# A change to a kernel

A Trainium2 kernel in raw Bass. Each change is traced through the code before it is run; then its result is given, and at the end why.

## The inputs

From the reference program:

~~~python
D_MODEL = 2048
BATCH = 1
SEQ = 256
DEPTH = 1
MIX_WIDTH = D_MODEL
RWKV_HEAD_DIM = 64
RWKV_WIDTH = MIX_WIDTH // 2
RWKV_HEADS = RWKV_WIDTH // RWKV_HEAD_DIM
DECAY_LORA = 64
AAA_LORA = 64
GATE_LORA = 160
DIFF_HEAD_DIM = 64
DIFF_V_DIM = 2 * DIFF_HEAD_DIM
DIFF_WIDTH = MIX_WIDTH // 2
DIFF_HEADS = DIFF_WIDTH // DIFF_V_DIM
DIFF_QK_WIDTH = 2 * DIFF_HEADS * DIFF_HEAD_DIM
Q_BLOCK = 128
ROPE_THETA = 10000.0
D_FF = ((8 * D_MODEL // 3 + 255) // 256) * 256
N_BRANCHES = 2
NORM_EPS = 1e-6
RWKV_GN_EPS = 64e-5
SUBLN_EPS = 1e-5
RWKV_SEG_SIZES = (RWKV_WIDTH, RWKV_WIDTH, RWKV_WIDTH, DECAY_LORA, DECAY_LORA, AAA_LORA, AAA_LORA, GATE_LORA)
RWKV_COLS = sum(RWKV_SEG_SIZES)
DIFF_COLS = 2 * DIFF_QK_WIDTH + DIFF_WIDTH
GATE_COLS = N_BRANCHES * D_MODEL
IN_COLS = RWKV_COLS + DIFF_COLS + GATE_COLS
kernel_name = 'hybrid_rwkv7_diffattn_macaron_encoder'
~~~

The reference program's inputs, by name, type and shape:

~~~text
x: float32 [1, 256, 2048]
ffn1_pre_g: float32 [1, 2048]
ffn1_w_gu: float32 [1, 2048, 11264]
ffn1_w_down: float32 [1, 5632, 2048]
ffn1_post_g: float32 [1, 2048]
mix_pre_g: float32 [1, 2048]
w_in: float32 [1, 2048, 10656]
mu_prev: float32 [1, 3488]
mu_next: float32 [1, 3488]
w0: float32 [1, 2, 1024]
w_up: float32 [1, 2, 64, 1024]
a0: float32 [1, 2, 1024]
a_up: float32 [1, 2, 64, 1024]
g_up: float32 [1, 160, 1024]
k_k: float32 [1, 1024]
k_a: float32 [1, 1024]
r_k: float32 [1, 16, 64]
gn_w: float32 [1, 1024]
gn_b: float32 [1, 1024]
lambda_q1: float32 [1, 64]
lambda_k1: float32 [1, 64]
lambda_q2: float32 [1, 64]
lambda_k2: float32 [1, 64]
subln_g: float32 [1, 128]
w_branch_a: float32 [1, 1024, 2048]
w_branch_b: float32 [1, 1024, 2048]
w_out: float32 [1, 2048, 2048]
mix_post_g: float32 [1, 2048]
ffn2_pre_g: float32 [1, 2048]
ffn2_w_gu: float32 [1, 2048, 11264]
ffn2_w_down: float32 [1, 5632, 2048]
ffn2_post_g: float32 [1, 2048]
~~~

## The kernel

This version passes the check below. Parts that the changes do not touch are left out, as marked.

~~~python
import math
from contextlib import ExitStack
import numpy as np
import concourse.bass as bass
from concourse import mybir
F32 = mybir.dt.float32
F32R = mybir.dt.float32r
ALU = mybir.AluOpType
ACT = mybir.ActivationFunctionType
AX = mybir.AxisListType
P = 128
D = 2048
T = 256
NT = T // P
KB = D // P
FF = ((8 * D // 3 + 255) // 256) * 256
CW = 512
# ... lines 18 to 21 left out
NPAIR = 8
# ... lines 23 to 26 left out
RCOLS = 3 * RW + 4 * LORA + GLORA
DCOLS = 3 * 1024
NBLK = -(-RCOLS // P)
C = 64
NC_ = T // C
NM = 2 * NPAIR
# ... lines 33 to 37 left out
QSLOTS = 1 + NM * 3 * NC_ + 2 * NC_
# ... lines 39 to 44 left out
R_F1, R_MIX, R_F2, R_MUP, R_MUN, R_W0 = 0, 16, 32, 48, 76, 104
# ... lines 46 to 66 left out
def layer(nc, a, out):
# ... lines 68 to 83 left out
    class Pass:
# ... lines 85 to 94 left out
        def uses(self, i, u):
            return (self.q0 + i * self.unroll + u) // 2 if isinstance(i, int) else \
                i * (self.unroll // 2) + (self.q0 + u) // 2
        def pair(self, u):
            return (self.q0 + u) % 2
# ... lines 100 to 107 left out
        ps = []
# ... lines 109 to 114 left out
    p_rw = Pass(6, 8, 2, CW, lambda i, u, j: rows_cols(wi, 0, j, (2 * i + u) * CW, CW))
    p_rw7 = Pass(1, 8, 1, RCOLS - 6 * CW, lambda i, u, j: rows_cols(wi, 0, j, 6 * CW, RCOLS - 6 * CW))
    p_dif = Pass(6, 8, 2, CW, lambda i, u, j: rows_cols(wi, 0, j, RCOLS + (2 * i + u) * CW, CW))
    p_gate = Pass(8, 8, 2, CW, lambda i, u, j: rows_cols(wi, 0, j, RCOLS + DCOLS + (2 * i + u) * CW, CW))
    p_br = Pass(8, 4, 2, CW, lambda i, u, j: rows_cols((w_branch_a[0], w_branch_b[0])[u], 0, j, i * CW, CW))
    p_out = Pass(4, 8, 2, CW, lambda i, u, j: rows_cols(w_out[0], 0, j, (2 * i + u) * CW, CW))
    ffn2 = make_ffn(ffn[1])
    passes = [p for g in ffn1 for p in g] + [p_rw, p_rw7, p_dif, p_gate, p_br, p_out] + [p for g in ffn2 for p in g]
# ... lines 123 to 126 left out
    gate_dram = scratch("gate_dram", (T, 2 * D))
# ... lines 128 to 130 left out
    n_dram = scratch("n_dram", (2, NM, NC_, C, C))
    z_dram = scratch("z_dram", (2, NM, NC_, C, C))
    ctx = ExitStack()
    with ctx:
# ... lines 135 to 138 left out
        ps = ctx.enter_context(nc.psum_tensor("ps", [P, 8, 512], F32))
# ... lines 140 to 149 left out
        headsum = kc[:, K_HEAD:K_MN]
        def room(*names):
            scope = ExitStack()
            tiles = [sb(scope, *n) for n in names]
            return scope, tiles
        def ffn_room(tag):
            return room(("h" + tag, [P, NT, D]), ("f" + tag, [P, NT, D]),
                        ("hthi" + tag, [P, 24, T], F32R), ("htlo" + tag, [P, 24, T], F32R),
                        ("sg" + tag, [P, NT, CW]), ("hm" + tag, [P, NT, CW]), ("gain" + tag, [P, D]))
        s1, F1 = ffn_room("1")
        vrows = F1[1]
        s1.close()
        s_proj, (proj, ybuf, vst, lgd, gupa, gupb, sqb, s16, gst, selt1) = room(
            ("proj", [P, NT, NBLK * P]), ("ybuf", [P, 2, T + 2]), ("vst", [P, 2, T]),
# ... lines 164 to 166 left out
        s_q, (q, beta, pend) = room(("q", [P, QSLOTS, C]), ("beta", [P, NM, T]), ("pend", [P, NM, NC_]))
        s_rk, (rr, kr, kkn, wup, aup, lwa) = room(
            ("rr", [P, NPAIR, T]), ("kr", [P, NPAIR, T]), ("kkn", [P, NPAIR, T]),
            ("wup", [P, RW]), ("aup", [P, RW]), ("lwa", [P, 2, T]))
        bst, vb1 = (q[:, QSLOTS - 8 + 4 * i:QSLOTS - 4 + 4 * i, :].rearrange("p c t -> p (c t)") for i in range(2))
        s_e, (dst_a, tz, ie, eie, ld, aa, kd, kds, nst) = room(
            ("dst_a", [P, 2, NT, CW]), ("tz", [P, 2, T]), ("ie", [P, 2, T]), ("eie", [P, 3, T]), ("ld", [P, T]), ("aa", [P, T]), ("kd", [P, T]),
# ... lines 174 to 180 stand in the diff
            ("wt", [P, 2, NC_, 2 * C]), ("gh", [P, 2, 2 * NC_, 2 * C]), ("sv", [P, 2, NC_, 2 * C]), ("ik", [P, NC_, 2 * C]), ("oc", [P, NPAIR, T]))
        s_r.close()
        s_q.close()
        s_y, (ythi, ytlo) = room(("ythi", [P, 16, T], F32R), ("ytlo", [P, 16, T], F32R))
        s_qkv, (qk, va, pa, pb) = room(("qk", [P, NT, 2 * RW]), ("va", [P, NT, RW]), ("pa", [P, RW]), ("pb", [P, RW]))
        s_n, (osq, o16, selt2, bo, gg) = room(
            ("osq", [P, 2, T]), ("o16", [NH, 4, T]), ("selt2", [NH, NPAIR * P]), ("bo", [P, NPAIR, T]), ("gg", [P, NPAIR, T]))
        s_n.close()
        s_t, (ra, rb, qt_, kt_, lamv, lamb, mx, su, pex, am, amt, ov, oj, os_) = room(
# ... lines 190 to 195 left out
        s_m, (gbuf, mg, mt) = room(("gbuf", [P, 2, 2, NT, CW]), ("mg", [P, NT, D]), ("mt", [P, NT, CW]))
        s_m.close()
        s_y.close()
        s2, F2 = ffn_room("2")
# ... lines 200 to 204 left out
        pair_free = [sem("pair_free0"), sem("pair_free1")]
# ... lines 206 to 213 left out
        st_out = [sem("st_out0"), sem("st_out1")]
# ... lines 215 to 220 left out
        za_mm, za_act, ex_in, ex_out, aa_ready, ra_ready, q_ready = (
            sem(n) for n in ("za_mm", "za_act", "ex_in", "ex_out", "aa_ready", "ra_ready", "q_ready"))
        bon_in, bon_mm, bon_st, bon_out, v1_in = (sem(n) for n in ("bon_in", "bon_mm", "bon_st", "bon_out", "v1_in"))
        n_mm, n_st, z_in, z_done, z_out, zs_in = (sem(n) for n in ("n_mm", "n_st", "z_in", "z_done", "z_out", "zs_in"))
        n_out = [sem("n_out0"), sem("n_out1")]
# ... lines 226 to 247 left out
        def slot_of(p, u, j):
            return (p.n0 + u * p.slots + j) % RING
        def walk(eng, p, slot, hooks=(), carried=(), skip=0):
            def turn(i, first):
# ... lines 252 to 276 left out
        def filler(steps):
            def fill(k):
                for _ in range(k):
                    next(steps, None)
# ... lines 281 to 293 left out
        def _(sp):
# ... lines 295 to 312 left out
        def _(act):
# ... lines 314 to 318 left out
            def split_hi(p):
                def slot(n, i, u, j):
                    s = slot_of(p, u, j)
                    k = p.n0 + u * p.slots + j
                    act.wait_ge(landed[s], i * (16 * p.unroll * p.slots // RING) + 16 * (k // RING + 1))
# ... lines 324 to 327 left out
            def ahead(p):
                for k in range(RING):
                    split_hi(p)(p.n0 + k, 0, 0, k)
            def sum_squares(nth, e, src, junk):
                for t in range(NT):
                    nc.scalar.activation(junk, src[:, t, :], ACT.Square,
                                         accum_out=sm[:, 6 * e + t:6 * e + t + 1]).then_inc(ss_ready, 1)
                    if t + 1 < NT:
                        act.wait_ge(ss_ready, NT * nth + t + 1)
            def transposed_hi(e, col):
                for k in range(KB):
# ... lines 339 to 342 left out
                    else:
                        nc.scalar.activation(uhi[:, k, :], bank, ACT.Identity,
                                             scale=vec[:, col + k:col + k + 1]).then_inc(ut_hi, 1)
            def chunk_squares(p, nth, F):
                def fn(i, u):
                    c = 2 * i + u
                    act.wait_ge(pair_free[p.pair(u)], p.uses(i, u) + 1)
                    if not (isinstance(c, int) and 4 * nth + c == 0):
                        act.wait_ge(fs_ready, 4 * nth + c)
# ... lines 352 to 356 left out
            def feed_forward(w, F, groups, e, pre_split):
                h, f, hthi, htlo, sg, hm, gain = F
                def group(g, gu, dn, carried):
                    f0, f1 = FF_GROUPS[g]
                    fb = w * FFC + f0
                    def silu(i):
                        if not (isinstance(i, int) and gu.uses(i, 1) == 0):
                            act.wait_ge(pair_free[gu.pair(1)], gu.uses(i, 1))
# ... lines 365 to 368 left out
                        last.then_inc(pair_free[gu.pair(0)], 1)
# ... lines 370 to 385 left out
            act.dma_start(F1[0][:, :, :], x[0].rearrange("(t p) d -> p t d", p=P)).then_inc(x_in, 16)
            ahead(passes[0])
            act.wait_ge(x_in, 16)
            junk1 = F1[2][:, 0:8, :].rearrange("p k t -> p (k t)")
            junk2 = F2[2][:, 0:8, :].rearrange("p k t -> p (k t)")
# ... lines 391 to 394 left out
            sum_squares(0, 0, F1[0], junk1)
            act.wait_ge(rstd_ready, 1)
            feed_forward(0, F1, ffn1, 0, True)
            ahead(p_rw)
            transposed_hi(1, R_MIX)
            sum_squares(1, 2, F1[0], junk1)
            act.wait_ge(rstd_ready, 3)
            def to_proj(p, c0):
                def fn(i, u):
                    act.wait_ge(slots_used, p.end(i, u))
                    for t in range(NT):
                        last = nc.scalar.activation(proj[:, t, bass.ds((p.unroll * i + u) * CW + c0, p.width)],
                                                    ps[:, 2 * p.pair(u) + t, 0:p.width], ACT.Identity, scale=rstd(2, t))
                    last.then_inc(pair_free[p.pair(u)], 1)
                return fn
            def to_stage(p, tile, func, before):
                def fn(i, u):
                    act.wait_ge(slots_used, p.end(i, u))
                    b = p.pair(u)
                    if not (isinstance(i, int) and i + before == 0):
                        act.wait_ge(st_out[b], 16 * i + 16 * before)
                    for t in range(NT):
                        last = nc.scalar.activation(tile[:, b, t, :], ps[:, 2 * b + t, :], func, scale=rstd(2, t))
                    last.then_inc(pair_free[b], 1)
                return fn
            act.wait_ge(h_saved, 16)
            carried = walk(act, p_rw, split_hi(p_rw), each_chunk(p_rw, to_proj(p_rw, 0)), (), skip=RING)
            carried = walk(act, p_rw7, split_hi(p_rw7), each_chunk(p_rw7, to_proj(p_rw7, 6 * CW)), carried)
            for _, fn in carried:
                fn()
            dif_out = to_stage(p_dif, dst_a, ACT.Identity, 0)
            first_gates = [lambda k=k: split_hi(p_gate)(p_gate.n0 + k, 0, 0, k) for k in range(RING)]
            fill = filler(in_steps(p_dif, split_hi(p_dif), each_chunk(p_dif, dif_out),
                                   first_gates[:-1] + [lambda: (first_gates[-1](), dif_out(2, 1))]))
            fill(LEAD + BEFORE_SHIFT)
            for n in range(NBLK):
# ... lines 431 to 435 left out
                fill(IN_SHIFT[n % 2])
# ... lines 437 to 441 left out
            for b in range(NPAIR):
# ... lines 443 to 448 left out
                fill(IN_KK[b % 2])
            act.wait_ge(kk_max, 1)
            nc.scalar.activation(s16[:, 1, :], s16[:, 0, :], ACT.Sqrt).then_inc(kk_sqrt, 1)
            for b in range(NPAIR):
# ... lines 453 to 455 left out
                nc.scalar.activation(gst[:, b % 2, :], ps[:, 4 + b % 2, 0:T], ACT.Copy).then_inc(g_st, 1)
                fill(IN_G[b % 2])
# ... lines 458 to 463 stand in the diff
                if m:
                    act.wait_ge(aa_ready, m)
                for w, col in ((0, D_W0), (1, D_A0)):
                    last = nc.scalar.activation(tz[:, w, :], ps[:, 4 + m % 2, w * T:(w + 1) * T], ACT.Tanh, scale=0.5,
                                                bias=vecd[:, col + 8 * d + b:col + 8 * d + b + 1])
                last.then_inc(za_act, 1)
                act.wait_ge(ex_in, m + 1)
                if m:
                    act.wait_ge(q_ready, m)
                    act.wait_ge(ra_ready, 2 * m)
# ... lines 474 to 479 stand in the diff
                fn()
            ahead(p_br)
            act.wait_ge(zs_in, 32)
            for b in range(2):
                act.wait_ge(st_out[b], 16 * 7)
# ... lines 485 to 496 left out
            for m in range(NM):
                if m + 1 < NM:
# ... lines 499 to 551 left out
            ahead(p_out)
            transposed_hi(2, None)
            for _, fn in walk(act, p_out, split_hi(p_out), each_chunk(p_out, chunk_squares(p_out, 1, F2)), (), skip=RING):
                fn()
            ahead(ffn2[0][0])
            transposed_hi(3, R_F2)
            sum_squares(2, 4, F2[0], junk2)
            act.wait_ge(rstd_ready, 5)
            feed_forward(1, F2, ffn2, 4, True)
        @block.vector
        def _(dve):
# ... lines 563 to 568 left out
            def split_lo(p):
                def slot(n, i, u, j):
                    s = slot_of(p, u, j)
                    dve.wait_ge(hi_ready, n + 1)
                    V.tensor_tensor(wlo[:, s, :, 0:p.width], raw[:, s, :, 0:p.width],
                                    whi[:, s, :, 0:p.width].bitcast(F32), ALU.subtract).then_inc(lo_ready, 1)
                return slot
            def ahead(p):
                for k in range(RING):
                    split_lo(p)(p.n0 + k, 0, 0, k)
            def mean_square(nth, e):
                dve.wait_ge(ss_ready, NT * (nth + 1))
                V.tensor_scalar(sm[:, MS[e]], sm[:, SS[e]], 1.0 / D, EPS, ALU.mult, ALU.add).then_inc(ms_ready, 1)
            def times_gain(p, nth, F):
                def fn(i, u):
                    c = 2 * i + u
                    dve.wait_ge(fs_ready, 4 * nth + c + 1)
                    dve.wait_ge(gain_in, 16 * (nth + 1))
                    f = F[1][:, :, bass.ds(c * CW, CW)]
                    V.tensor_tensor(f, f, F[6][:, bass.ds(c * CW, CW)].unsqueeze(1).broadcast_to((P, NT, CW)),
                                    ALU.mult).then_inc(fg_ready, 1)
                return fn
# ... lines 591 to 598 stand in the diff
                        V.tensor_tensor(ulo[:, k, :], bank, hi, ALU.subtract).then_inc(ut_lo, 1)
# ... lines 600 to 612 stand in the diff
                    for t in range(NT):
                        hc = h[:, t, c * CW:(c + 1) * CW]
                        V.scalar_tensor_tensor(out=hc, in0=f[:, t, c * CW:(c + 1) * CW], scalar=rstd(e, t), in1=hc,
                                               op0=ALU.mult, op1=ALU.add).then_inc(h_ready, 1)
            def feed_forward(w, F, groups, e):
                h, f, hthi, htlo, sg, hm, gain = F
                def group(g, gu, dn, carried):
                    f0, f1 = FF_GROUPS[g]
                    fb = w * FFC + f0
                    def times_up(i):
                        dve.wait_ge(pair_free[gu.pair(0)], gu.uses(i, 0) + 1)
                        dve.wait_ge(slots_used, gu.end(i, 1))
                        for t in range(NT):
                            last = V.scalar_tensor_tensor(out=hm[:, t, :], in0=ps[:, 2 * gu.pair(1) + t, :],
                                                          scalar=rstd(e, t), in1=sg[:, t, :], op0=ALU.mult, op1=ALU.mult)
                        last.then_inc(pair_free[gu.pair(1)], 1)
# ... lines 629 to 635 left out
                    def to_f(i, u):
                        dve.wait_ge(slots_used, dn.end(i, u))
                        for t in range(NT):
                            dst, src = f[:, t, bass.ds((2 * i + u) * CW, CW)], ps[:, 2 * dn.pair(u) + t, :]
                            last = V.tensor_tensor(dst, dst, src, ALU.add) if g else V.tensor_copy(dst, src)
                        last.then_inc(pair_free[dn.pair(u)], 1)
                    carried = walk(dve, gu, split_lo(gu), [(3, 1, times_up), (9, 1, h_lo)], carried,
                                   skip=RING if g == 0 else 0)
                    carried = walk(dve, dn, split_lo(dn), each_chunk(dn, to_f) + (gain_hooks(dn, 2 * w, F) if g else []), carried)
# ... lines 645 to 650 left out
            ahead(passes[0])
# ... lines 652 to 658 left out
            V.tensor_scalar(vecd[:, 60:68], vec[:, R_KA:R_KA + 8], 0.5, None, ALU.mult)
            V.tensor_scalar(vecd[:, 68:76], vec[:, R_KA:R_KA + 8], -0.5, 1.0, ALU.mult, ALU.add)
            V.tensor_scalar(vecd[:, 76:77], vec[:, R_SUB:R_SUB + 1], 1.0 - LAM_INIT, None, ALU.mult).then_inc(vec_ready, 1)
# ... lines 662 to 670 stand in the diff
            fill = filler(in_steps(p_dif, split_lo(p_dif), [],
                                   [lambda k=k: split_lo(p_gate)(p_gate.n0 + k, 0, 0, k) for k in range(RING)]))
            fill(LEAD + BEFORE_SHIFT)
# ... lines 674 to 677 left out
            for n, j in enumerate(BLOCKS):
# ... lines 679 to 691 left out
                fill(IN_SHIFT[n % 2])
# ... lines 693 to 695 left out
            fill(sum(IN_KK) * NPAIR // 2)
# ... lines 697 to 700 left out
            fill(sum(IN_G) * NPAIR // 2)
# ... lines 702 to 711 left out
            def n_evac(m):
                dve.wait_ge(n_mm, m + 1)
                if m >= 2:
                    dve.wait_ge(n_out[m % 2], 32 * (m // 2))
                V.tensor_tensor(nst[:, m % 2, :, :], ps[:, 6 + m % 2, 0:T].rearrange("p (c t) -> p c t", c=NC_),
                                kc[:, K_MN:K_M1].unsqueeze(1).broadcast_to((P, NC_, C)), ALU.mult).then_inc(n_st, 1)
            def bonus(b):
                dve.wait_ge(bon_mm, b + 1)
# ... lines 720 to 726 stand in the diff
                r_, k_, kk_ = rr[:, b, sgn], kr[:, b, sgn], kkn[:, b, sgn]
                dve.wait_ge(za_act, m + 1)
                link(V.tensor_scalar(ld[:, :], tz[:, 0, :], -0.5 * DECAY, -0.5 * DECAY, ALU.mult, ALU.add))
# ... lines 730 to 741 left out
                if d == 0:
                    if b:
                        dve.wait_ge(bon_mm, b)
                    link(V.tensor_copy(kds[:, :], kd[:, :]))
                else:
                    link(V.tensor_tensor(kds[:, :], kds[:, :], kd[:, ::-1], ALU.add))
                    V.scalar_tensor_tensor(out=kds[:, :], in0=kds[:, :], scalar=vec[:, R_RK + b:R_RK + b + 1],
# ... lines 749 to 755 left out
                V.tensor_copy(pend[:, m, :], ch(eie[:, 0, :])[:, :, C - 1]).then_inc(q_ready, 1)
                if m:
                    n_evac(m - 1)
# ... lines 759 to 768 stand in the diff
                    link(V.memset(ones, 1.0))
                    return
                if s >= C - 1:
                    return
                n = C - 1 - s
                prod = zt[:, 0:s * n].rearrange("p (c t) -> p c t", c=s)
                rest = z[:, 0:s, s + 1:C]
                link(V.tensor_tensor(prod, z[:, 0:s, s:s + 1].broadcast_to((P, s, n)),
                                     z[:, s:s + 1, s + 1:C].broadcast_to((P, s, n)), ALU.mult))
                if s == C - 2:
# ... lines 779 to 788 stand in the diff
            V.memset(sv[0:C, 1, 0, :], 0.0).then_inc(sv_zero, 1)
            def ends(m):
                if m >= 2:
                    dve.wait_ge(gh_mm, 2 * (m - 1))
                at = 1 + 3 * NC_ * NM + NC_ * (m % 2)
# ... lines 794 to 818 left out
                    V.tensor_copy(oc[:, b, :], src).then_inc(o_ready, 1)
            for m in range(2):
# ... lines 821 to 826 stand in the diff
                    masked_ab(m + 2)
                to_oc(m)
                dve.wait_ge(o_ready, m + 1)
                if m + 1 < NM:
# ... lines 831 to 854 left out
            for t in range(NT):
# ... lines 856 to 864 left out
            def maps(g):
                for v2 in range(2):
# ... lines 867 to 873 left out
                    pair = mx[:, 2 * v2:2 * v2 + 2, :]
                    V.tensor_scalar(pair, pair, -0.125, None, ALU.mult).then_inc(mx_ready, 1)
                for v2 in range(2):
# ... lines 877 to 879 left out
                    pair = su[:, 2 * v2:2 * v2 + 2, :]
                    link(V.reciprocal(pair, pair))
                    link(V.tensor_tensor(pair[:, :, 1], pair[:, :, 1], lamb[:, 5:6].broadcast_to((P, 2)), ALU.mult))
# ... lines 883 to 905 left out
            def merge_a(i, u=0):
                dve.wait_ge(slots_used, p_br.end(i, 0))
                dve.wait_ge(gt_in[i % 2], 32 * (i // 2 + 1))
                for t in range(NT):
                    last = V.tensor_tensor(mg[:, t, i * CW:(i + 1) * CW], ps[:, 2 * p_br.pair(0) + t, :],
                                           gbuf[:, i % 2, 0, t, :], ALU.mult)
                last.then_inc(pair_free[p_br.pair(0)], 1)
            def merge_b(i, u=1):
                dve.wait_ge(slots_used, p_br.end(i, 1))
                for t in range(NT):
                    last = V.tensor_tensor(mt[:, t, :], ps[:, 2 * p_br.pair(1) + t, :], gbuf[:, i % 2, 1, t, :], ALU.mult)
                last.then_inc(pair_free[p_br.pair(1)], 1)
                dve.wait_ge(pair_free[p_br.pair(1)], p_br.uses(i, 1) + 1)
# ... lines 919 to 921 left out
            for i in range(4):
                for k in range(8):
                    if i or k >= RING:
                        split_lo(p_br)(p_br.n0 + 8 * i + k, 0, 2 * i + k // 4, k % 4)
# ... lines 926 to 930 left out
            ahead(p_out)
            transposed_lo(2, None)
            def out_to_f(i, u):
                dve.wait_ge(slots_used, p_out.end(i, u))
                for t in range(NT):
                    last = V.tensor_copy(F2[1][:, t, bass.ds((2 * i + u) * CW, CW)], ps[:, 2 * p_out.pair(u) + t, :])
                last.then_inc(pair_free[p_out.pair(u)], 1)
# ... lines 938 to 946 stand in the diff
            post_norm(5, 2, F2, 0.5)
        @block.tensor
        def _(pe):
            mm = nc.tensor.matmul
            def product(p, hi, lo, ready=None):
                def slot(n, i, u, j):
                    s = slot_of(p, u, j)
                    first = isinstance(i, int) and i == 0 and u == 0
                    if first and ready is not None:
                        ready(j)
                    if j == 0 and not (isinstance(i, int) and p.uses(i, u) == 0):
                        pe.wait_ge(pair_free[p.pair(u)], p.uses(i, u))
                    pe.wait_ge(lo_ready, n + 1)
                    for k in range(SB):
                        a, b = hi(u, SB * j + k), lo(u, SB * j + k)
                        for t in range(NT):
                            o = ps[:, 2 * p.pair(u) + t, 0:p.width]
                            at, bt = a[:, t * P:(t + 1) * P], b[:, t * P:(t + 1) * P]
                            w_, l_ = whi[:, s, k, 0:p.width], wlo[:, s, k, 0:p.width]
                            mm(o, at, w_, start=(j == 0 and k == 0), stop=False)
                            mm(o, at, l_, start=False, stop=False)
                            last = mm(o, bt, w_, start=False, stop=(j == p.slots - 1 and k == SB - 1))
                    last.then_inc(slots_used, 1)
                return slot
            def from_u(p, e):
                return product(p, lambda u, k: uhi[:, k, :], lambda u, k: ulo[:, k, :],
                               (lambda j: pe.wait_ge(ut_lo, ut_base(e) + SB * (j + 1))) if e is not None else None)
            def transpose_u(e, src, nth):
                for k in range(KB):
                    if nth and k % (CW // P) == 0:
                        pe.wait_ge(h_ready, H_PARTS * (nth - 1) + NT * (k // (CW // P) + 1))
                    if k >= 4:
                        pe.wait_ge(ut_lo, ut_base(e) + k - 3)
                    for t in range(NT):
                        last = nc.tensor.transpose(ps[:, 4 + k % 4, t * P:(t + 1) * P], src[:, t, k * P:(k + 1) * P], ident)
                    last.then_inc(ut_done, 1)
            def feed_forward(w, F, groups, e):
                h, f, hthi, htlo, sg, hm, gain = F
                def group(g, gu, dn, carried):
                    f0, f1 = FF_GROUPS[g]
                    fb = w * FFC + f0
                    def turn_h(i):
                        pe.wait_ge(pair_free[gu.pair(1)], gu.uses(i, 1) + 1)
                        if not (isinstance(i, int) and fb + i == 0):
                            pe.wait_ge(ht_lo, 2 * (fb + i))
                        for b in range(2):
                            for k in range(2):
                                for t in range(NT):
# ... lines 995 to 998 left out
                    def h_ready_(j):
                        if j == 0:
                            pe.wait_ge(ht_lo, 2 * (fb + f1 - f0 - 1))
                        if j == dn.slots - 2:
# ... lines 1003 to 1016 left out
            transpose_u(0, F1[0], 0)
            feed_forward(0, F1, ffn1, 0)
            transpose_u(1, F1[0], 1)
            for p in (p_rw, p_rw7):
                walk(pe, p, from_u(p, 1 if p is p_rw else None))
            fill = filler(in_steps(p_dif, from_u(p_dif, None), [], []))
            fill(BEFORE_SHIFT)
            pe.wait_ge(pair_free[p_rw7.pair(0)], p_rw7.uses(0, 0) + 1)
            pe.wait_ge(pair_free[p_rw.pair(1)], p_rw.uses(2, 1) + 1)
            for n, j in enumerate(BLOCKS):
# ... lines 1027 to 1029 left out
                for t in range(NT):
                    last = nc.tensor.transpose(ps[0:w, 4 + n % 4, t * P:(t + 1) * P], proj[:, t, j * P:j * P + w], ident)
                last.then_inc(sh_t, 1)
                fill(IN_SHIFT[n % 2])
            for b in range(NPAIR):
                pe.wait_ge(kk_sq, b + 1)
                mm(ps[0:NH, 6, 0:T], kc[:, K_SEL + NH * b:K_SEL + NH * (b + 1)], sqb[:, b % 2, :],
                   start=(b == 0), stop=(b == NPAIR - 1)).then_inc(kk_sum, 1)
                fill(IN_KK[b % 2])
            pe.wait_ge(gd_ready, 1)
            pe.wait_ge(par_in, 16 * 5)
            for b in range(NPAIR):
# ... lines 1042 to 1044 left out
                mm(o, gupa[:, b * P:(b + 1) * P], lgd[:, 0, :], start=True, stop=False)
                mm(o, gupb[:, b * P:(b + 1) * P], lgd[0:32, 1, :], start=False, stop=True).then_inc(g_mm, 1)
                fill(IN_G[b % 2])
            pe.wait_ge(kk_rec, 1)
            for b in range(NPAIR):
                if b >= 2:
                    pe.wait_ge(kk_ready, b - 1)
                mm(ps[:, 6 + b % 2, 0:T], selt1[:, b * P:(b + 1) * P], s16[:, 0, :], start=True, stop=True).then_inc(kk_bc, 1)
            def low_rank(m):
# ... lines 1054 to 1061 stand in the diff
                mm(ps[:, 4 + m % 2, T:2 * T], aup[rows, b * P:(b + 1) * P], lwa[rows, 1, sgn],
                   start=True, stop=True).then_inc(za_mm, 1)
            def n_products(m):
                pe.wait_ge(q_ready, m + 1)
# ... lines 1066 to 1071 stand in the diff
                    for h in range(2):
                        r = slice(C * h, C * (h + 1))
                        last = mm(ps[r, 6 + m % 2, c * C:(c + 1) * C], beta[r, m, c * C:(c + 1) * C],
# ... lines 1075 to 1080 left out
            for m in range(NM):
                fill(IN_CHUNKS[m % 2])
                n_products(m)
# ... lines 1084 to 1091 stand in the diff
            pe.wait_ge(zs_in, 32)
            for b in range(2):
                pe.wait_ge(pair_free[b], (p_gate.q0 + 8 - b + 1) // 2)
            def alpha_beta(m, c):
# ... lines 1096 to 1100 left out
                dd = 1 + 3 * NC_ * NM + NC_ * (m % 2) + c
                for h in range(2):
                    r = slice(C * h, C * (h + 1))
                    o = ps[r, c // 2, (c % 2) * 4 * C:(c % 2 + 1) * 4 * C]
                    mm(o[:, 0:2 * C], beta[r, m, c * C:(c + 1) * C], q[r, at:dd + 1:dd - at, :], start=True, stop=True)
                    last = mm(o[:, 2 * C:4 * C], q[r, at + 2, :], q[r, 0:at + 2:at + 1, :], start=True, stop=True)
                if c % 2:
                    last.then_inc(ab_mm, 1)
            def values_t(m):
# ... lines 1110 to 1117 left out
                for c in range(NC_):
                    last = mm(ps[C:P, 2, c * P:(c + 1) * P], vt[:, c * C:(c + 1) * C], ident, start=True, stop=True)
                last.then_inc(vt_mm, 1)
            def w_products(m):
# ... lines 1122 to 1124 left out
                for c in range(NC_):
                    for h in range(2):
                        r = slice(C * h, C * (h + 1))
                        last = mm(ps[r, 3, c * P:(c + 1) * P], zs[r, NC_ * m + c, :], mb[r, m % 2, c, 2 * C:4 * C],
                                  start=True, stop=True)
                last.then_inc(w_mm, 1)
            def gh_products(m):
# ... lines 1132 to 1135 left out
                for c in range(NC_):
                    at = 1 + 3 * (NC_ * m + c)
                    dd = 1 + 3 * NC_ * NM + NC_ * (m % 2) + c
                    for h in range(2):
                        r = slice(C * h, C * (h + 1))
                        o = ps[:, 4 + h, c * P:(c + 1) * P]
                        mm(o, wt[r, m % 2, c, :], mb[r, m % 2, c, 0:2 * C], start=True, stop=False)
                        last = mm(o, ik[r, c, :], q[r, at:dd + 1:dd - at, :], start=False, stop=True)
                        if c == NC_ - 1:
                            last.then_inc(gh_mm, 1)
            def recur(m, c):
# ... lines 1147 to 1154 left out
                if c < NC_ - 1:
                    for h in range(2):
                        last = mm(ps[0:C, 6, h * C:(h + 1) * C], gh[:, m % 2, NC_ * h + c, C:2 * C],
                                  sv[:, m % 2, c, h * C:(h + 1) * C], start=True, stop=True)
                    last.then_inc(s_mm, 1)
                for h in range(2):
                    last = mm(ps[C * h:C * (h + 1), 7, c * C:(c + 1) * C], sv[:, m % 2, c, h * C:(h + 1) * C],
# ... lines 1162 to 1181 left out
            pe.wait_ge(ab_ready, 2 * NM)
            pe.wait_ge(o_ready, NM)
# ... lines 1184 to 1189 left out
            for b in range(NPAIR):
                if b >= 4:
                    pe.wait_ge(gn_cent, b - 3)
                mm(ps[:, 4 + b % 4, 0:T], selt2[:, b * P:(b + 1) * P], o16[:, 0, :], start=True, stop=True).then_inc(gn_bc, 1)
# ... lines 1194 to 1198 left out
            for b in range(NPAIR):
                if b >= 4:
                    pe.wait_ge(ya_y, b - 3)
                mm(ps[:, 4 + b % 4, 0:T], selt2[:, b * P:(b + 1) * P], o16[:, 3, :], start=True, stop=True).then_inc(gn_bc2, 1)
            pe.wait_ge(ya_y, NPAIR)
            pe.wait_ge(roped, 2 * NT)
            pe.wait_ge(k_roped, 2 * NT)
# ... lines 1206 to 1265 left out
            transpose_u(3, F2[0], 2)
            feed_forward(1, F2, ffn2, 3)
        @block.gpsimd
        def _(pool):
# ... lines 1270 to 1278 left out
            def gain(F, g):
                pool.dma_start(F[6][:, :], g.partition_broadcast(P)).then_inc(gain_in, 16)
# ... lines 1281 to 1286 left out
            gain(F1, ffn[0][3][0])
# ... lines 1288 to 1290 left out
            pool.dma_start(h_dram.rearrange("(t p) d -> p t d", p=P), F1[0][:, :, :]).then_inc(h_saved, 16)
# ... lines 1292 to 1296 left out
            def store_chunk(c):
                b = p_dif.pair(c % 2)
                pool.wait_ge(pair_free[b], p_dif.uses(c // 2, c % 2) + 1)
                pool.dma_start(dif_dram[:, c * CW:(c + 1) * CW].rearrange("(t p) n -> p t n", p=P),
                               dst_a[:, b, :, :]).then_inc(st_out[b], 16)
            def stores():
                for n in range(p_dif.chunks * p_dif.slots):
                    if n and n % p_dif.slots == 0:
                        store_chunk(n // p_dif.slots - 1)
                    yield
            fill = filler(stores())
            fill(BEFORE_SHIFT + (NBLK - NPAIR) // 2 * sum(IN_SHIFT))
            for b in range(NPAIR):
                pool.wait_ge(shifted, NBLK - NPAIR + b + 1)
                pool.dma_start(v_dram[b], vst[:, b % 2, :]).then_inc((v_out0, v_out1)[b % 2], 16)
                fill(IN_SHIFT[b % 2])
            fill(sum(IN_KK) * NPAIR // 2)
            for b in range(NPAIR):
                pool.wait_ge(g_st, b + 1)
                pool.dma_start(g_dram[b], gst[:, b % 2, :]).then_inc(g_out[b % 2], 16)
                fill(IN_G[b % 2])
            pool.wait_ge(v_out0, 16 * 4)
            pool.wait_ge(v_out1, 16 * 4)
# ... lines 1320 to 1330 stand in the diff
                    if b:
                        pool.wait_ge(bon_st, b)
                    pool.dma_start(vb1[:, :], v_dram[b]).then_inc(v1_in, 16)
                sgn = slice(None, None, -1) if d else slice(None)
                s0 = 1 + 3 * NC_ * m
                qv = q[:, s0:s0 + 3 * NC_, :].rearrange("p (c w) t -> p c w t", w=3)
                ch = lambda a: a.rearrange("p (c t) -> p c t", c=NC_)
# ... lines 1338 to 1351 stand in the diff
            pool.wait_ge(n_out[1], 32 * (NM // 2))
# ... lines 1353 to 1374 stand in the diff
                    pool.wait_ge(gh_mm, 2 * m)
                at = 1 + 3 * NC_ * m
# ... lines 1377 to 1391 left out
            kappas(NM - 1)
            pool.wait_ge(gh_mm, 2 * NM)
# ... lines 1394 to 1400 left out
            for t in range(NT):
# ... lines 1402 to 1411 left out
            gates = gate_dram.rearrange("(t p) (w n) -> p w t n", p=P, w=2)
# ... lines 1413 to 1419 left out
            pool.dma_start(F2[0][:, :, :], h_dram.rearrange("(t p) d -> p t d", p=P)).then_inc(h_back, 16)
            gain(F2, mix_post_g[0])
# ... lines 1422 to 1424 left out
            gain(F2, ffn[1][3][0])
            inverse_norm(5)
            for c in range(D // CW):
                cols = slice(c * CW, (c + 1) * CW)
                pool.wait_ge(h_ready, 2 * H_PARTS + NT * (c + 1))
                pool.dma_start(out[0].rearrange("(t p) d -> p t d", p=P)[:, :, cols], F2[0][:, :, cols]).then_inc(out_done, 16)
# ... lines 1431 to 1449 left out
~~~

## The check

Each version is built for the chip and then run in the instruction-level simulator with its race detector on. The run must end, and the outputs must be finite and agree with the reference within bounds. A version can fail by a data race, a semaphore race, a deadlock, NaN or inf, wrong values, a read of memory that it has not written, or a refusal by the build. The simulator fills memory that was never written with NaN and refuses most reads of bytes that still belong to an earlier tile.

## Change 1, to the kernel above

~~~diff
--- before.py
+++ after.py
@@ -174,7 +174,8 @@
             ("kds", [P, T]), ("nst", [P, 2, NC_, C]))
         s_e.close()
         s_rk.close()
-        s_z, (z, zt, gst_g) = room(("z", [P, C, C]), ("zt", [P, 32 * 32]), ("gst_g", [P, 2, NT, CW]))
+        s_z, (z, zt, _, gst_g) = room(("z", [P, C, C]), ("zt", [P, 32 * 32]), ("z_gap", [P, 24 * 256]),
+                                      ("gst_g", [P, 2, NT, CW]))
         s_z.close()
         s_r, (zs, vb, vrev, mb, wt, gh, sv, ik, oc) = room(
             ("zs", [P, NM * NC_, C]), ("vb", [P, T]), ("vrev", [P, T]), ("mb", [P, 2, NC_, 4 * C]),
@@ -458,6 +459,11 @@
             act.wait_ge(kk_ready, NPAIR)
             act.wait_ge(g_out[0], 16 * (NPAIR // 2))
             act.wait_ge(g_out[1], 16 * (NPAIR // 2))
+            n_out_dst = n_dram.rearrange("h m c s t -> h m s c t")
+            def stage_out(m):
+                act.wait_ge(n_st, m + 1)
+                for h in range(2):
+                    act.dma_start(n_out_dst[h, m], nst[C * h:C * (h + 1), m % 2, :, :]).then_inc(n_out[m % 2], 16)
             for m in range(NM):
                 b, d = m // 2, m % 2
                 act.wait_ge(za_mm, m + 1)
@@ -474,6 +480,10 @@
                 nc.scalar.activation(eie[:, 0:2, :], ie[:, :, :], ACT.Exp)
                 nc.scalar.activation(eie[:, 2, :], ie[:, 0, :], ACT.Exp, scale=-1.0).then_inc(ex_out, 1)
                 fill(IN_CHUNKS[m % 2])
+                if m >= 2:
+                    stage_out(m - 2)
+            stage_out(NM - 2)
+            stage_out(NM - 1)
             fill(1)
             carried = walk(act, p_gate, split_hi(p_gate), each_chunk(p_gate, to_stage(p_gate, gst_g, ACT.Sigmoid, 3)), (), skip=RING)
             for _, fn in carried:
@@ -591,8 +601,10 @@
             def gain_hooks(p, nth, F):
                 fn = times_gain(p, nth, F)
                 return [(5, 1, lambda i: fn(i, 1)), (p.slots + 5, 0, lambda i: fn(i, 0))]
-            def transposed_lo(e, col):
+            def transposed_lo(e, col, first=None):
                 for k in range(KB):
+                    if first is not None and k in (6, 10):
+                        split_lo(first)(first.n0 + (2 if k == 6 else 3), 0, 0, 2 if k == 6 else 3)
                     dve.wait_ge(ut_hi, ut_base(e) + k + 1)
                     bank, hi = ps[:, 4 + k % 4, 0:T], uhi[:, k, :].bitcast(F32)
                     if col is None:
@@ -600,13 +612,16 @@
                     else:
                         V.scalar_tensor_tensor(out=ulo[:, k, :], in0=bank, scalar=vec[:, col + k:col + k + 1], in1=hi,
                                                op0=ALU.mult, op1=ALU.subtract).then_inc(ut_lo, 1)
-            def post_norm(e, nth, F, weight):
+            def post_norm(e, nth, F, weight, first=None):
                 h, f = F[0], F[1]
                 dve.wait_ge(fs_ready, 4 * (nth + 1))
                 link(V.tensor_reduce(sm[:, SS[e]], sm[:, QS].rearrange("p (t c) -> p t c", t=NT), AX.X, ALU.add))
                 V.tensor_scalar(sm[:, MS[e]], sm[:, SS[e]], 1.0 / D / weight ** 2, EPS / weight ** 2,
                                 ALU.mult, ALU.add).then_inc(ms_ready, 1)
                 times_gain(None, nth, F)(1, 1)
+                if first is not None:
+                    for k in range(2):
+                        split_lo(first)(first.n0 + k, 0, 0, k)
                 dve.wait_ge(rstd_ready, e + 1)
                 dve.wait_ge(fg_ready, 4 * (nth + 1))
                 for c in range(D // CW):
@@ -662,9 +677,8 @@
             mean_square(0, 0)
             dve.wait_ge(rstd_ready, 1)
             feed_forward(0, F1, ffn1, 0)
-            post_norm(1, 0, F1, 0.5)
-            ahead(p_rw)
-            transposed_lo(1, R_MIX)
+            post_norm(1, 0, F1, 0.5, p_rw)
+            transposed_lo(1, R_MIX, p_rw)
             mean_square(1, 2)
             for p in (p_rw, p_rw7):
                 walk(dve, p, split_lo(p), [], (), skip=RING if p is p_rw else 0)
@@ -720,7 +734,7 @@
                 dve.wait_ge(v1_in, 16 * (b + 1))
                 if b:
                     dve.wait_ge(bon_out, 16 * b)
-                V.tensor_tensor(bst[:, :], ps[:, 5, 0:T], vb1[:, :], ALU.mult).then_inc(bon_st, 1)
+                V.tensor_tensor(bst[:, :], ps[:, 6, T:2 * T], vb1[:, :], ALU.mult).then_inc(bon_st, 1)
             for m in range(NM):
                 b, d = m // 2, m % 2
                 sgn = slice(None, None, -1) if d else slice(None)
@@ -759,10 +773,13 @@
                 if d == 0 and b:
                     bonus(b - 1)
                 fill(IN_CHUNKS[d])
-            fill(1)
             n_evac(NM - 1)
             bonus(NPAIR - 1)
+            fill(1)
             ones = z[:, :, :].rearrange("p c t -> p (c t)")[:, 0:C * C:C + 1]
+            def steps_before(k):
+                first, last = 8, slots - 11
+                return min(max(k - first, 0) * (C - 1) // (last - first), C - 1)
             def step(s):
                 if s == 0:
                     dve.wait_ge(z_in, 16)
@@ -779,10 +796,12 @@
                     V.tensor_tensor(rest, rest, prod, ALU.add).then_inc(z_done, 1)
                 else:
                     link(V.tensor_tensor(rest, rest, prod, ALU.add))
-            for k in range(p_gate.chunks * p_gate.slots):
+            slots = p_gate.chunks * p_gate.slots
+            for k in range(slots):
                 if k >= RING:
                     split_lo(p_gate)(p_gate.n0 + k, 0, k // p_gate.slots, k % p_gate.slots)
-                step(k)
+                for s in range(steps_before(k), steps_before(k + 1)):
+                    step(s)
             ahead(p_br)
             dve.wait_ge(zs_in, 32)
             V.memset(sv[0:C, 0, 0, :], 0.0)
@@ -821,6 +840,8 @@
                 ends(m)
                 masked_ab(m)
             masked_gh(0)
+            dve.wait_ge(st_out[0], 16 * 7)
+            dve.wait_ge(st_out[1], 16 * 7)
             for m in range(NM):
                 if m + 2 < NM:
                     ends(m + 2)
@@ -938,9 +959,8 @@
             carried = walk(dve, p_out, split_lo(p_out), each_chunk(p_out, out_to_f) + gain_hooks(p_out, 1, F2), (), skip=RING)
             carried[0][1]()
             dve.wait_ge(h_back, 16)
-            post_norm(3, 1, F2, 1.0)
-            ahead(ffn2[0][0])
-            transposed_lo(3, R_F2)
+            post_norm(3, 1, F2, 1.0, ffn2[0][0])
+            transposed_lo(3, R_F2, ffn2[0][0])
             mean_square(2, 4)
             dve.wait_ge(rstd_ready, 5)
             feed_forward(1, F2, ffn2, 4)
@@ -1054,8 +1074,6 @@
                 b, d = m // 2, m % 2
                 if m >= 2:
                     pe.wait_ge(za_act, m - 1)
-                if m == 2 * (m // 2) + 1 and b:
-                    pe.wait_ge(bon_st, b)
                 rows = slice(LORA * d, LORA * (d + 1))
                 sgn = slice(None, None, -1) if d else slice(None)
                 mm(ps[:, 4 + m % 2, 0:T], wup[rows, b * P:(b + 1) * P], lwa[rows, 0, sgn], start=True, stop=True)
@@ -1066,6 +1084,8 @@
                 pe.wait_ge(ra_ready, 2 * m + 2)
                 if m >= 2:
                     pe.wait_ge(n_st, m - 1)
+                    if m % 2 == 0:
+                        pe.wait_ge(bon_st, m // 2)
                 else:
                     pe.wait_ge(kk_ready, NPAIR)
                 for c in range(NC_):
@@ -1084,8 +1104,8 @@
                 if m % 2:
                     b = m // 2
                     pe.wait_ge(bon_in, b + 1)
-                    pe.wait_ge(za_act, m + 1)
-                    mm(ps[:, 5, 0:T], headsum[:, :], kds[:, :], start=True, stop=True).then_inc(bon_mm, 1)
+                    pe.wait_ge(n_st, m)
+                    mm(ps[:, 6, T:2 * T], headsum[:, :], kds[:, :], start=True, stop=True).then_inc(bon_mm, 1)
                 if m + 2 < NM:
                     low_rank(m + 2)
             walk(pe, p_gate, from_u(p_gate, None))
@@ -1320,11 +1340,6 @@
             pool.wait_ge(g_out[0], 16 * 4)
             pool.wait_ge(g_out[1], 16 * 4)
             pool.wait_ge(kk_ready, NPAIR)
-            n_out_dst = n_dram.rearrange("h m c s t -> h m s c t")
-            def stage_out(m):
-                pool.wait_ge(n_st, m + 1)
-                for h in range(2):
-                    pool.dma_start(n_out_dst[h, m], nst[C * h:C * (h + 1), m % 2, :, :]).then_inc(n_out[m % 2], 16)
             for m in range(NM):
                 b, d = m // 2, m % 2
                 if d == 0:
@@ -1338,14 +1353,11 @@
                 pool.wait_ge(ex_out, m + 1)
                 G.tensor_tensor(qv[:, :, 0, :], ch(rr[:, b, sgn]), ch(eie[:, 0, :]), ALU.mult).then_inc(ra_ready, 1)
                 G.tensor_tensor(qv[:, :, 2, :], ch(kkn[:, b, sgn]), ch(eie[:, 1, :]), ALU.mult).then_inc(ra_ready, 1)
-                if m:
-                    stage_out(m - 1)
                 if d == 0 and b:
                     pool.wait_ge(bon_st, b)
                     pool.dma_start(bonus_dram[b - 1], bst[:, :]).then_inc(bon_out, 16)
                 fill(IN_CHUNKS[d])
             store_chunk(p_dif.chunks - 1)
-            stage_out(NM - 1)
             pool.wait_ge(bon_st, NPAIR)
             pool.dma_start(bonus_dram[NPAIR - 1], bst[:, :]).then_inc(bon_out, 16)
             pool.wait_ge(n_out[0], 32 * (NM // 2))
@@ -1353,22 +1365,21 @@
             pool.wait_ge(bon_out, 16 * NPAIR)
             pool.dma_start(z[:, :, :].rearrange("p c t -> p (c t)"),
                            n_dram.rearrange("h m c s t -> (h m c) (s t)")).then_inc(z_in, 16)
-            for i in range(p_gate.turns):
-                for u in range(2):
-                    b = p_gate.pair(u)
-                    pool.wait_ge(pair_free[b], p_gate.uses(i, u) + 1)
-                    c0 = (2 * i + u) * CW
-                    pool.dma_start(gate_dram[:, c0:c0 + CW].rearrange("(t p) n -> p t n", p=P),
+            def store_gates(chunks):
+                for c in chunks:
+                    b = p_gate.pair(c % 2)
+                    pool.wait_ge(pair_free[b], p_gate.uses(c // 2, c % 2) + 1)
+                    pool.dma_start(gate_dram[:, c * CW:(c + 1) * CW].rearrange("(t p) n -> p t n", p=P),
                                    gst_g[:, b, :, :]).then_inc(st_out[b], 16)
+            store_gates(range(6))
             pool.wait_ge(z_done, 1)
             pool.dma_start(z_dram.rearrange("h m c s t -> (h m c) (s t)"),
                            z[:, :, :].rearrange("p c t -> p (c t)")).then_inc(z_out, 16)
             pool.wait_ge(z_out, 16)
-            pool.wait_ge(st_out[0], 16 * 7)
-            pool.wait_ge(st_out[1], 16 * 7)
             for h in range(2):
                 pool.dma_start(zs[C * h:C * (h + 1), :, :],
                                z_dram[h].rearrange("m c s t -> s (m c) t")).then_inc(zs_in, 16)
+            store_gates(range(6, 8))
             pool.wait_ge(zs_in, 32)
             def kappas(m):
                 if m:
~~~

### Trace

**1. Hunks in order.**
- `z_gap` (24 KiB) goes between `zt` and `gst_g`, so `gst_g` moves.
- `stage_out` is defined on ACT; it reads `nst`, waits on `n_st`, increments `n_out`.
- ACT calls it two iterations late, with two calls after the loop.
- `transposed_lo` gets `first`: lo splits of slots 2 and 3 at k = 6 and 10. `post_norm` gets `first`: splits 0 and 1.
- Both `ahead` calls on `p_rw` and `ffn2[0][0]` go.
- `bonus` reads bank 6, columns T:2T, instead of bank 5.
- DVE's `fill(1)` moves after `n_evac`/`bonus`. `steps_before` respreads `step`.
- DVE waits for `st_out` 112 before the `m` loop.
- PE: the `bon_st` wait moves from `low_rank` to `n_products`; the bonus matmul waits on `n_st` instead of `za_act`.
- Pool loses `stage_out` and the `st_out` waits; gate stores split into 0-5 and 6-7, around the `zs` load.

**2. Where `gst_g` lands.** In KiB from the start of the `s_rk` room: z 0-16, zt 16-20, z_gap 20-44, gst_g (2·2·512·4 bytes) 44-52. The `s_r` room: zs 0-16, vb and vrev 16-18, mb 18-26, wt 26-30, gh 30-38, sv 38-42, ik 42-44, oc 44-52. So `gst_g` coincides with `oc` alone. The older rooms: rr, kr, kkn 0-24, wup, aup 24-32, lwa 32-34, dst_a 34-42, tz 42-44, ie 44-46, eie 46-49, ld, aa, kd 49-52, kds 52-53, nst 53-55. The peak stays 55, so no space is added. Four names unpack from four tiles.

**3. Can ACT's first gate write hit a live `eie`, `ld`, `aa` or `kd`?** That write waits for `slots_used` of `p_gate`, which PE produces after `n_products(15)`. That call waits for `q_ready` 16 and `ra_ready` 32. The DVE increment sits on `pend`, its last `eie` read of the iteration; Pool's `ra_ready` increments sit on its `eie` reads. Ordered. `nst`, which a DMA may still be reading, lies at 53-55, outside `gst_g`.

**4. ACT `stage_out`: is there a cycle through `n_out`?** DVE runs `n_evac(m)` in iteration m+1 and, for m ≥ 2, waits for `32 * (m // 2)`.
- `n_evac(2)`, iteration 3, wants n_out[0] = 32, from `stage_out(0)` at the end of ACT iteration 2. That waits `n_st` 1, from DVE iteration 1.
- A middle trip: `n_evac(8)` in DVE iteration 9 wants 128, from calls 0, 2, 4, 6; the last is in ACT iteration 8 and needs `n_st` 7, from DVE iteration 7.
- Last: `n_evac(15)` wants 224, from odd calls 1 to 13; call 13 is in ACT iteration 15.

ACT iteration m needs `ex_in` m+1, `q_ready` m and `ra_ready` 2m, none from DVE iteration m+1. The trailing calls wait `n_st` 15 and 16; DVE supplies them without ACT's last `fill(1)`. Each pair of DMAs adds 32, and the next pair of that parity needs an `n_st` that follows the full count, so counts cannot mix.

**5. Did Pool's removed `n_st` waits protect anything else?** Pool loads `z` over `rr` and `kr` after `n_out[0]`, `n_out[1]`, `bon_st` and `bon_out`. The full `n_out` counts imply all 16 evacuations and both `nst` and `n_dram` transfers. The order holds with the DMAs on ACT.

**6. Bank 6: can PE write it while DVE reads?** The Trainium skill's PSUM page says two engines in one bank and quadrant collide, even at disjoint columns.
- m = 1: the bonus matmul waits `n_st` 1, so `n_evac(0)` has left bank 6.
- m = 2: `n_products(2)` waits `n_st` 1 and `bon_st` 1, so `bonus(0)` has read it.
- m = 14: `bon_st` 7 covers `bonus(6)`. m = 15: `n_st` 15 covers `n_evac(14)`.

Between a bonus matmul and the next even product, PE uses banks 4-5 in `low_rank`, and the staged projections use pairs, banks 0-3. A `start=True` clearing the bank's bits harms no open group: the bonus matmul is a complete group, and the products' data are already evacuated. After m = 15, bank 6 is reused only past `zs_in`, which descends from Pool's `bon_st` 8.

**7. New PE waits: a cycle?** At m = 3, `n_st` 3 is `n_evac(2)` in DVE iteration 3, needing `n_mm` 3, already issued. At m = 4, `bon_st` 2 is `bonus(1)` in DVE iteration 4, after `q_ready` 5; it needs `bon_mm` 2 (PE iteration 3), `v1_in` 32 and `bon_out` 16 (Pool iteration 2). All earlier.

**8. Bank 5 after the removed waits.** Only `low_rank` and ACT's Tanh remain there in this loop. `low_rank(m)` keeps `za_act` m-1, which covers the Tanh of m-2 in that bank. `kds` keeps `bon_in` and `bon_mm`.

**9. Lo splits.** Do four splits replace `ahead`? `RING` is on a left-out line; the printed `k // 4, k % 4` fits 4, but does not prove it. Order is n0, n0+1, n0+2, n0+3, as PE's `lo_ready` count needs. ACT does `ahead(p_rw)` and `ahead(ffn2[0][0])` before its `transposed_hi`, so the splits in `post_norm` do not wait on `h_ready`. PE transposes all 16 blocks before the product, so splitting at k = 6 and 10 blocks nothing.

**10. `fill(1)` and steps.** DVE's moved fill needs ACT's last gate hi split, after ACT's wait for `n_st` 16; DVE now provides that first, so the move avoids the cycle that the old order would have made. With slots = 64, `last` is 53: steps_before(8) = 0, (9) = 63//45 = 1, (30) = 30, (53) = 63. Steps 0 to 62 run once each; step 62 raises `z_done`. `slots` is assigned before the first call.

**11. Gate stores.** ACT chunks 6 and 7 wait for the stores of 4 and 5, both in `range(6)`, so waiting for `z_done` between cannot lock. `zs` overwrites `z` after `z_out`. The `sv` and `gh` region held `dst_a`: chunks 0 and 1 on ACT wait `st_out` 48, and Pool's gate `pair_free` waits carry that to `zs_in`. `oc` is first written by `to_oc(0)`, behind DVE's `st_out[0]` and `st_out[1]` = 112 (3 + 4 stores each).

**12. Later read of `gate_dram`.** Pool no longer waits on `st_out`. It waits `gh_mm` 2·NM first; those products use `mb` written by `masked_ab` inside DVE's loop, after the `st_out` waits. The load lines are left out.

**13. Weighing.** No fault was found. The riskiest new access is DVE's `oc` write over in-flight `gst_g` stores, closed by `dve.wait_ge(st_out[1], 16 * 7)` and its twin; the next is bank 6, closed by the `n_st` and `bon_st` waits. The unseen value of `RING` is the residual doubt. The expected result is a pass.

Verdict before the run: it passes the check (chance of passing: 88 in 100).

### Result

The version passed the check.

## Why change 1 passed

A near version failed with a data race:

~~~text
PsumBankConflict: PSUM bank conflict (core 0): DVE READ(ps) and the earlier PE WRITE(ps) both use PSUM bank 7, partitions 0-31, and nothing orders them: the earlier instruction is PE instruction #4826 and engine DVE is only synchronized with PE instructions through #4825.
Prior Instruction I-11856 :  PE Matmult wait:S[bon_st]>=7 out=[dt.float32@ps_set+3840:[[4096, 128], [1, 256]]] in=[dt.float32@kds_set:[[256, 128], [1, 256]], dt.float32@kc_set+256:[[1216, 128], [1, 128]]] start_tensor_calc=True stop_tensor_calc=True tile_size=(128, 128) tile_position=(0, 0)  update:S[bon_mm]++1
[cut]
~~~

From that version to this one (the hunks that bear on the fault; 3 others are left out):

~~~diff
--- before.py
+++ after.py
@@ -734,5 +735,5 @@
                 if b:
                     dve.wait_ge(bon_out, 16 * b)
-                V.tensor_tensor(bst[:, :], ps[:, 7, T:2 * T], vb1[:, :], ALU.mult).then_inc(bon_st, 1)
+                V.tensor_tensor(bst[:, :], ps[:, 6, T:2 * T], vb1[:, :], ALU.mult).then_inc(bon_st, 1)
             for m in range(NM):
                 b, d = m // 2, m % 2
@@ -1082,4 +1085,6 @@
                 if m >= 2:
                     pe.wait_ge(n_st, m - 1)
+                    if m % 2 == 0:
+                        pe.wait_ge(bon_st, m // 2)
                 else:
                     pe.wait_ge(kk_ready, NPAIR)
@@ -1100,7 +1105,6 @@
                     b = m // 2
                     pe.wait_ge(bon_in, b + 1)
-                    if b:
-                        pe.wait_ge(bon_st, b)
-                    mm(ps[:, 7, T:2 * T], headsum[:, :], kds[:, :], start=True, stop=True).then_inc(bon_mm, 1)
+                    pe.wait_ge(n_st, m)
+                    mm(ps[:, 6, T:2 * T], headsum[:, :], kds[:, :], start=True, stop=True).then_inc(bon_mm, 1)
                 if m + 2 < NM:
                     low_rank(m + 2)
~~~

The bonus matmul shares a bank with a product that DVE evacuates. In this version it writes bank 6, columns T:2T, on odd m. `pe.wait_ge(n_st, m)` makes `n_evac(m - 1)` finish reading bank 6 first. The next even product waits `pe.wait_ge(bon_st, m // 2)`, so the bonus read is over too. The odd product sits in bank 7, so the last `n_evac(15)` meets no bonus write.

The near version wrote bank 7, behind `n_products(m)` of the same odd m, with `bon_in` and, for b above 0, `bon_st` as its only waits; neither concerns the evacuation of that product. The blamed matmul waits `bon_st>=7`, hence b = 7, m = 15; its offset 3840 is 7·512 + 256. The DVE read is likely `n_evac(NM - 1)`: its `n_mm` wait reaches PE through #4825, likely the last product, not #4826.

For earlier odd m, `dve.wait_ge(bon_mm, b)` before the `kds` copy precedes `n_evac(m)`; after the loop nothing does.

The rule is the message's, and the Trainium skill's PSUM page agrees: two engines in one bank and quadrant need an order even at disjoint columns. The kernel before the change kept bonus in bank 5, apart from the evacuations, ordered by `za_act` and `bon_st`.

On a chip. No chip run of this version is shown, and a pass in the simulator leaves that open.

The trace in hindsight. The forecast was right. Step 6 decided it: `n_st` 1 before the first bonus write, `bon_st` 7 before the product of m = 14 and `n_st` 15 at m = 15 recount correctly. Steps 2, 4, 10 and 11 also recount: `gst_g` at 44-52 KiB over `oc` alone, `n_out` 128 and 224, steps 0 to 62 once each, `st_out` 112. Step 9 rested on the unprinted `RING`, and step 12 on load lines left out; the pass settles both doubts for the simulator only. The trace ranked the `oc` write above bank 6, while the near run failed on the bonus bank.

To carry over. When a matmul output moves into a spare half of another product's PSUM bank, check both directions of order against every evacuation of that bank, the last one after the loop included, since a wait inside the loop body may be what ordered the earlier ones.
